# A change to a kernel

A Trainium2 kernel in Tile. Each change is traced through the code before it is run; then its result is given, and at the end why.

## The inputs

From the reference program:

~~~python
D_MODEL = 2048
BATCH = 1
SEQ = 256
DEPTH = 1
PLE_DIM = 256
EPS = 1e-6
SSM_HEAD_DIM = 64
SSM_INNER = D_MODEL
SSM_HEADS = SSM_INNER // SSM_HEAD_DIM
SSM_GROUPS = 4
SSM_STATE = 128
SSM_CONV = 4
SSM_CHUNK = 128
SSM_HPG = SSM_HEADS // SSM_GROUPS
SSM_CONV_CH = SSM_INNER + 2 * SSM_GROUPS * SSM_STATE
ATT_HEAD_DIM = 64
ATT_HEADS = D_MODEL // ATT_HEAD_DIM
ATT_KV_HEADS = ATT_HEADS // 4
ATT_REP = ATT_HEADS // ATT_KV_HEADS
ATT_INNER = ATT_HEADS * ATT_HEAD_DIM
ATT_KV_DIM = ATT_KV_HEADS * ATT_HEAD_DIM
WINDOW = 128
ROPE_THETA = 500000.0
ROPE_DIM = ATT_HEAD_DIM // 4
MIX_WIDTH = SSM_INNER + ATT_INNER
IN_WIDTH = SSM_INNER + SSM_CONV_CH + SSM_HEADS + ATT_INNER + 2 * ATT_KV_DIM
D_FF = 256 * ((8 * D_MODEL // 3 + 255) // 256)
FFN_CONV = 3
kernel_name = 'hymba_ssd_swa_convffn_ple'
~~~

The reference program's inputs, by name, type and shape:

~~~text
x: float32 [1, 256, 2048]
p: float32 [1, 1, 256, 256]
positions: int32 [1, 256]
attn_norm_g: float32 [1, 2048]
w_in: float32 [1, 2048, 8224]
conv_w: float32 [1, 4, 3072]
conv_b: float32 [1, 3072]
dt_bias: float32 [1, 32]
a_log: float32 [1, 32]
d_skip: float32 [1, 32]
ssm_norm_g: float32 [1, 2048]
q_norm_g: float32 [1, 64]
k_norm_g: float32 [1, 64]
sinks: float32 [1, 32]
w_out: float32 [1, 4096, 2048]
ffn_norm_g: float32 [1, 2048]
w_up: float32 [1, 2048, 11264]
ffn_conv_w: float32 [1, 3, 11264]
ffn_conv_b: float32 [1, 11264]
w_down: float32 [1, 5632, 2048]
ple_norm_g: float32 [1, 2048]
w_ple_gate: float32 [1, 2048, 2048]
w_ple_proj: float32 [1, 256, 2048]
ple_post_g: float32 [1, 2048]
~~~

## The kernel

This version passes the check below. Parts that the changes do not touch are left out, as marked.

~~~python
import math
from contextlib import ExitStack
from fractions import Fraction
import numpy as np
import concourse.bass as bass
import concourse.tile as tile
from concourse import mybir
from concourse._compat import with_exitstack
F32 = mybir.dt.float32
F32R = mybir.dt.float32r
I32 = mybir.dt.int32
U16 = mybir.dt.uint16
AF = mybir.ActivationFunctionType
ALU = mybir.AluOpType
AX = mybir.AxisListType
PSUM = bass.MemoryType.PSUM
P = 128
T = 256
NB = T // P
D = 2048
KT = D // P
EPS = 1e-6
NC = 512
# ... lines 24 to 30 stand in the diff
HALF = ROPE // 2
THETA = 500000.0
NEG = -3.0e38
DFF = 5632
NPAIR = DFF // NC
SEGS = [2, 2, 2, 2, 2, 1]
PI = Fraction("3.14159265358979323846264338327950288419716939937510582097494459230781640628620899")
ROUND = 12582912.0
def _parts(value, *bits):
    out = []
    for n in bits:
        head = Fraction(round(value * 2**n), 2**n)
        out.append(float(head))
        value -= head
    return out + [float(np.float32(float(value)))]
def _turns(value):
# ... lines 47 to 69 left out
):
    nc = tc.nc
    V, S, G, PE = nc.vector, nc.scalar, nc.gpsimd, nc.tensor
    lead = ctx.enter_context(tc.tile_pool(name="lead", bufs=1)).tile([P, 480], F32, tag="lead", name="lead")
    wp = ctx.enter_context(tc.tile_pool(name="wp", bufs=WB))
    act = ctx.enter_context(tc.tile_pool(name="act", bufs=1))
    const = ctx.enter_context(tc.tile_pool(name="const", bufs=1))
    small = ctx.enter_context(tc.tile_pool(name="small", bufs=2))
# ... lines 78 to 86 left out
    def sb(pool, shape, tag, dt=F32, bufs=None):
        kw = {} if bufs is None else {"bufs": bufs}
        size = math.prod(shape[1:]) * (2 if dt in (mybir.dt.bfloat16, U16) else 4)
        tags = sizes.setdefault(pool.id, {})
        tags[tag] = max(tags.get(tag, 0), -(-size // 32) * 32 * (bufs or pool.bufs))
        return pool.tile(shape, dt, tag=tag, name=nm(tag), **kw)
    def fill(pool):
        n = -sum(sizes[pool.id].values()) % LINE
        if n:
            G.memset(sb(pool, [P, n // 4], "fill", bufs=1), 0.0)
    def acc_pair():
        return [ps_acc.tile([P, NC], F32, tag=f"acc{b}", name=nm(f"acc{b}")) for b in range(NB)]
    def tr_tile():
        return ps_tr.tile([P, NC], F32, tag="tr", name=nm("tr"))
    def ms_tile():
        return ps_ms.tile([P, NC], F32, tag="ms", name=nm("ms"))
    hp = ctx.enter_context(tc.tile_pool(name="hp", bufs=1))
    hres = [sb(hp, [P, D], f"h{b}") for b in range(NB)]
    mix = ExitStack()
    yp_ = mix.enter_context(tc.tile_pool(name="yp", bufs=3))
# ... lines 107 to 119 left out
    first = [load_first(0, KW), load_first(1, KW)]
    ps = ms_tile()
    one = nc.const_aps.tensor(1.0, [P, NC], mybir.dt.bfloat16)
    for _ in range(8):
        PE.matmul(ps, lhsT=one[:, :P], rhs=one, start=True, stop=True)
    ident = sb(const, [P, P], "ident")
    V.memset(ident, 1.0)
    G.affine_select(out=ident, in_=ident, compare_op=ALU.is_equal, fill=0.0, base=0, pattern=[[-1, P]], channel_multiplier=1)
    triu = sb(const, [P, P], "triu")
    sel = sb(const, [64, 32], "sel")
    V.tensor_tensor(out=sel, in0=ident[:64, :32], in1=ident[:64, 32:64], op=ALU.add)
    V.memset(triu, 1.0)
    G.affine_select(out=triu, in_=triu, compare_op=ALU.is_ge, fill=0.0, base=0, pattern=[[1, P]], channel_multiplier=-1)
    band = sb(const, [P, 2 * P], "band")
    V.memset(band, 0.0)
    G.affine_select(out=band[:, :P], in_=band[:, :P], compare_op=ALU.is_gt, fill=NEG, base=0, pattern=[[1, P]], channel_multiplier=-1)
    G.affine_select(out=band[:, P:], in_=band[:, P:], compare_op=ALU.is_ge, fill=NEG, base=0, pattern=[[-1, P]], channel_multiplier=1)
# ... lines 137 to 141 left out
    scw = sb(const, [P, 24 * 5], "scw")
    rw = sb(const, [P, 256], "rows")
    dtb, alog, dsk, sink = (rw[:, i * 32 : (i + 1) * 32] for i in range(4))
    qg, kg_ = rw[:, 128:192], rw[:, 192:256]
    g_attn, g_ffn, g_ple, g_ssm = (gn[:, i * KT : (i + 1) * KT] for i in range(4))
    posi = sb(const, [P, NB], "posi", I32)
    def rstd(ss, n, cols, tag):
        t = sb(small, [P, cols], "rs_t")
        V.tensor_scalar(t, ss, 1.0 / n, EPS, op0=ALU.mult, op1=ALU.add)
        r = sb(small, [P, cols], tag)
        G.tensor_tensor(out=r, in0=t, in1=nhalf[:, :cols], op=ALU.pow)
        return r
    def split(src, hi, lo, scale=None):
        if scale is None:
            S.copy(hi, src)
            V.tensor_tensor(out=lo, in0=src, in1=hi.bitcast(F32), op=ALU.subtract)
        else:
            S.activation(out=hi, in_=src, func=AF.Copy, scale=scale)
            V.scalar_tensor_tensor(out=lo, in0=src, scalar=scale, in1=hi.bitcast(F32), op0=ALU.mult, op1=ALU.subtract)
    def load_w(src, kt=KW, pieces=1):
        w = sb(wp, [P, KW, NC], "w", bufs=WR)
        wh = sb(wp, [P, KW, NC], "wh", F32R)
        wl = sb(wp, [P, KW, NC], "wl", F32R)
        n = kt * NC // pieces
        w2, wh2, wl2 = (t.rearrange("p a b -> p (a b)") for t in (w, wh, wl))
        for i in range(pieces):
            s = slice(i * n, (i + 1) * n)
            nc.sync.dma_start(w2[:, s], src[:, s])
            split(w2[:, s], wh2[:, s], wl2[:, s])
        return wh, wl
    def products(acc, lhs, w, k0, kt, total, apart=False):
        wh, wl = w
        order = [(i, b) for i in range(kt) for b in range(NB)]
        if apart:
            order.sort(key=lambda ib: ib[1])
        for i, b in order:
            k = k0 + i
            hi, lo = lhs(k, b)
            PE.matmul(acc[b], lhsT=hi, rhs=wh[:, i, :], start=(k == 0), stop=False)
            PE.matmul(acc[b], lhsT=hi, rhs=wl[:, i, :], start=False, stop=False)
            PE.matmul(acc[b], lhsT=lo, rhs=wh[:, i, :], start=False, stop=(k == total - 1))
# ... lines 183 to 185 left out
    class Lhs:
        def __init__(self, pool, kt, tag):
            self.t = [
                (sb(pool, [P, KG, T], f"{tag}h{g}", F32R), sb(pool, [P, KG, T], f"{tag}l{g}", F32R))
                for g in range((kt + KG - 1) // KG)
            ]
        def part(self, k):
            h, l = self.t[k // KG]
            return h[:, k % KG, :], l[:, k % KG, :]
        def __call__(self, k, b):
            h, l = self.part(k)
            return h[:, b * P : (b + 1) * P], l[:, b * P : (b + 1) * P]
    def transpose_split(src, lhs, k0, gain=None):
        for half in range(2):
            tr = tr_tile().rearrange("p (a t) -> p a t", a=2)
            for i in range(2):
                f = half * 2 + i
                for b in range(NB):
                    PE.transpose(tr[:, i, b * P : (b + 1) * P], src[b][:, f * P : (f + 1) * P], ident)
            k = k0 + half * 2
            if gain is None:
                h, l = lhs.t[k // KG]
                j = k % KG
                split(tr, h[:, j : j + 2, :], l[:, j : j + 2, :])
            else:
                for i in range(2):
                    h, l = lhs.part(k + i)
                    split(tr[:, i, :], h, l, gain[:, k + i : k + i + 1])
    def conv_tile(ps, dst, taps, bias):
        n = len(taps)
        S.activation(out=dst, in_=ps, func=AF.Identity, scale=taps[n - 1], bias=bias)
        for s in range(1, n):
            V.scalar_tensor_tensor(
                out=dst[:, s:], in0=ps[:, : T - s], scalar=taps[n - 1 - s], in1=dst[:, s:], op0=ALU.mult, op1=ALU.add
# ... lines 220 to 245 stand in the diff
        return a.rearrange("p (a b) -> p a b", a=m)
    aT = Lhs(act, KT, "a")
    ssx = sb(small, [P, NB], "ssx", bufs=1)
    rx = sb(const, [P, NB], "rx")
    dtT = sb(small, [64, T], "hsq")
    acc_b, acc_c = acc_pair(), acc_pair()
    with xin_:
        wd = sb(xin, [P, KT, 32], "wd")
        dhl = sb(xin, [P, KT, 64], "dhl", F32R)
        for k in range(KT):
            w, xt = first[k] if k < len(first) else load_first(k)
            hi, lo = aT.part(k)
            if k == 0:
                V.tensor_scalar_mul(hi, xt, g_attn[:, :1])
                V.scalar_tensor_tensor(out=lo, in0=xt, scalar=g_attn[:, :1], in1=hi.bitcast(F32), op0=ALU.mult, op1=ALU.subtract)
            else:
                split(xt, hi, lo, g_attn[:, k : k + 1])
            wh = sb(wp, [P, KW, NC], "wh", F32R)
            wl = sb(wp, [P, KW, NC], "wl", F32R)
            for c in range(0, KW, 1 if k == 0 else KW):
                cs = slice(c, c + 1 if k == 0 else KW)
# ... lines 267 to 273 left out
            if k == 3:
                nc.sync.dma_start(wd, w_dt)
                nc.sync.dma_start(scw, ssm_cw)
                nc.sync.dma_start(rw, rows.partition_broadcast(P))
                nc.sync.dma_start(posi, pos)
                split(wd, dhl[:, :, :32], dhl[:, :, 32:])
            if k in (5, 9):
# ... lines 281 to 283 left out
                S.activation(out=xs, in_=hres[b], func=AF.Square, accum_out=ssx[:, b : b + 1])
        rx_ = rstd(ssx, D, NB, "rx_")
        V.tensor_copy(rx, rx_)
        ps = ms_tile()
        for k in range(KT):
            hi, lo = aT.part(k)
            if k:
                PE.matmul(ps[:32, :T], lhsT=dhl[:, k, :32], rhs=lo, start=False, stop=False)
            PE.matmul(ps[:64, :T], lhsT=dhl[:, k, :], rhs=hi, start=(k == 0), stop=(k == KT - 1))
# ... lines 293 to 303 stand in the diff
            V.tensor_tensor(out=hs, in0=hs, in1=acc[b], op=ALU.add)
    def next_lhs(lhs, ss, n, gain):
        for b in range(NB):
            sq = sb(small, [P, NC], "hsq")
            S.activation(out=sq, in_=hres[b][:, n * NC : (n + 1) * NC], func=AF.Square, accum_out=ss[:, b, n : n + 1])
        transpose_split([hres[b][:, n * NC : (n + 1) * NC] for b in range(NB)], lhs, 4 * n, gain)
    def finish_rstd(ss, tag):
        s1 = sb(small, [P, NB], "s1")
        V.tensor_reduce(out=s1, in_=ss, axis=AX.X, op=ALU.add)
        return rstd(s1, D, NB, tag)
    def project(lhs, w, i0, ni, after=None):
        for n in range(4):
            acc = acc_pair()
            gemm(acc, lhs, [w[i, n] for i in range(i0 * KG // KW, (i0 + ni) * KG // KW)])
            add_to_h(acc, n)
# ... lines 319 to 523 stand in the diff
                V.tensor_copy(posf, posi)
                ang = sb(rp, [P, NB, HALF], "ang")
                for j in range(HALF):
                    f = float(np.float32(THETA) ** np.float32(-2.0 * j / ROPE))
                    V.tensor_scalar_mul(ang[:, :, j], posf, f)
                n1, n2, kk, turn, mid, low = (sb(rp, [P, NB, HALF], t) for t in ("n1", "n2", "kk", "turn", "mid", "low"))
                def nearest(dst, src, scale):
                    V.tensor_scalar(dst, src, scale, ROUND, op0=ALU.mult, op1=ALU.add)
                    V.tensor_scalar_sub(dst, dst, ROUND)
                def add(dst, src, c):
                    V.scalar_tensor_tensor(out=dst, in0=src, scalar=c, in1=dst, op0=ALU.mult, op1=ALU.add)
                per_turn = 1.0 / (2.0 * math.pi)
                circle = _parts(2 * PI, 11, 24)
                rest = float(np.float32(circle[1] + circle[2]))
                f1, f2 = _turns(Fraction(2**13)), _turns(Fraction(2**24))
# ... lines 539 to 592 stand in the diff
    with tc.tile_pool(name="att_s", bufs=2) as as_, tc.tile_pool(name="att", bufs=2, reuse_waits="tile") as ap_, tc.tile_pool(name="ps_sc", bufs=1, space=PSUM) as ps_sc:
        qscaled = sb(as_, [P, HD], "qgs", bufs=1)
        V.tensor_scalar_mul(qscaled, qg, HD**-0.5)
        nsink = sb(as_, [P, 32], "nsink", bufs=1)
        V.tensor_scalar_mul(nsink, sink, -1.0)
        def turned(table, gain, tag):
            t = sb(as_, [P, NB, HALF], tag, bufs=1)
            V.tensor_tensor(out=t, in0=table, in1=gain.unsqueeze(1).to_broadcast([P, NB, HALF]), op=ALU.mult)
            return t
        qa, qc = qscaled[:, :HALF], qscaled[:, HALF:ROPE]
        qrope = [turned(t, g, f"qr{i}") for i, (t, g) in enumerate(((cos_t, qa), (sin_t, qc), (cos_t, qc), (sin_t, qa)))]
        krope = [cos_t, sin_t, cos_t, sin_t]
# ... lines 605 to 658 stand in the diff
                    for e in range(2):
                        es = slice(e * HD, (e + 1) * HD)
                        PE.matmul(
# ... lines 662 to 691 stand in the diff
                    for kb in range(b + 1):
                        for e in range(2):
                            PE.matmul(
                                v3(o[e * HD : (e + 1) * HD, kv * 2 * P : (kv + 1) * 2 * P], 2),
                                lhsT=v[kb][:, vs],
                                rhs=pT[e][:, :, kb, :],
                                start=(kb == 0),
# ... lines 699 to 726 stand in the diff
    rh = finish_rstd(ssh, "rh")
    mix.close()
    pp = ctx.enter_context(tc.tile_pool(name="pe", bufs=1))
    pe = [sb(pp, [P, D], f"pe{b}") for b in range(NB)]
    fcw = sb(pp, [P, 88 * 4], "fcw")
    nc.scalar.dma_start(fcw, ffn_cw)
    fill(pp)
    ph = sb(pp, [P, 2, T], "ph", F32R)
    pl = sb(pp, [P, 2, T], "pl", F32R)
    ssp = sb(small, [P, NB, 4], "ssp", bufs=1)
    pt_ = v3(pe[0][:, : 2 * T], 2)
    nc.scalar.dma_start(pt_, pT)
    split(pt_, ph, pl)
# ... lines 740 to 748 left out
                sq = sb(small, [P, NC], "hsq")
                S.activation(out=sq, in_=pc, func=AF.Square, accum_out=ssp[:, b, n : n + 1])
    with tc.tile_pool(name="ffn", bufs=2) as fp:
        def up(c):
# ... lines 753 to 755 left out
            for b in range(NB):
                u_ = sb(fp, [P, NC], f"u{b}", bufs=1)
                S.activation(out=u_, in_=acc[b], func=AF.Copy, scale=rh[:, b : b + 1])
                half = sb(fp, [P, 2 * NC], f"half{b}", U16, 1)
                G.tensor_copy(half.rearrange("p (a n) -> p a n", a=2), u_.bitcast(U16).rearrange("p (n a) -> p a n", a=2))
                flip = sb(fp, [P, 8, P], f"flip{b}", U16, 1)
# ... lines 762 to 790 left out
    with tc.tile_pool(name="ple", bufs=2) as lp:
# ... lines 792 to 809 left out
def _cols(w, c0, n=NC):
# ... lines 811 to 830 left out
    z0, x0, b0, c0, d0, q0 = 0, 2048, 4096, 4608, 5120, 5152
    k0, v0 = q0 + 2048, q0 + 2560
    order = [b0, c0]
# ... lines 834 to 863 left out
~~~

## The check

Each version is built for the chip and then run in the instruction-level simulator with its race detector on. The run must end, and the outputs must be finite and agree with the reference within bounds. A version can fail by a data race, a semaphore race, a deadlock, NaN or inf, wrong values, a read of memory that it has not written, or a refusal by the build. The simulator fills memory that was never written with NaN and refuses most reads of bytes that still belong to an earlier tile. Tile gives a tile its slot at its first write; tiles of one tag take their slots in the order in which the code first writes them, while other ready work may be reordered; a deadlock over slots is found when the kernel is built.

## Change 1, to the kernel above

~~~diff
--- before.py
+++ after.py
@@ -24,7 +24,7 @@
 KG = 4
 KW = 2
 WB = 4
-WR = 7
+WR = 6
 LINE = 512
 HD = 64
 ROPE = 16
@@ -220,26 +220,28 @@
             )
     def halves(t):
         return t.bitcast(U16).rearrange("p (n a) -> p a n", a=2)
-    def transposed(pool, n, put):
-        half = sb(pool, [P, 2, n], "half", U16)
-        put(half)
-        flip = sb(pool, [P, 2 * n // P, P], "flip", U16)
-        nc.sync.dma_start_transpose(flip, half.rearrange("p a n -> p (a n)"))
-        return flip
+    def turn(pool, half):
+        n = half.shape[1] * half.shape[2]
+        flip = sb(pool, [P, 2 * NC * NB // P, P], "flip", U16)
+        nc.sync.dma_start_transpose(flip[:, : n // P, :], half.rearrange("p a n -> p (a n)"))
+        return flip[:, : n // P, :].rearrange("p (a c) t -> p a c t", a=2)
     def together(dst, flip):
-        G.tensor_copy(dst.bitcast(U16).rearrange("p c (t a) -> p c t a", a=2), flip.rearrange("p (a c) t -> p c t a", a=2))
-    def flipped(pool, dst, n, put):
-        together(dst, transposed(pool, n, put))
+        G.tensor_copy(dst.bitcast(U16).rearrange("p c (t a) -> p c t a", a=2), flip.rearrange("p a c t -> p c t a"))
+    def half_tile(pool, n=NB * NC):
+        return sb(pool, [P, 2, NB * NC], "half", U16).rearrange("p a n -> p (a n)")[:, : 2 * n].rearrange("p (a n) -> p a n", a=2)
     def to_channels(pool, t):
-        flips = [
-            transposed(pool, NC, lambda half: G.tensor_copy(half, halves(t[:, b * NC : (b + 1) * NC]))) for b in range(NB)
-        ]
-        for b in range(NB):
-            together(v3(t, 4)[:, :, b * P : (b + 1) * P], flips[b])
+        half = half_tile(pool)
+        G.tensor_copy(half, halves(t))
+        flip = turn(pool, half)
+        yield 5
+        for b in range(NB):
+            together(v3(t, 4)[:, :, b * P : (b + 1) * P], flip[:, :, b * 4 : (b + 1) * 4])
     def convolve(src, dst, cw, ntap, c0):
         for f in range(4):
             w = cw[:, (c0 + f) * (ntap + 1) : (c0 + f + 1) * (ntap + 1)]
             conv_tile(src[:, f, :], dst[:, f, :], [w[:, j : j + 1] for j in range(ntap)], w[:, ntap : ntap + 1])
+            if f % 2:
+                yield 1
     def bc(a, n):
         return a.unsqueeze(2).to_broadcast([P, a.shape[1], n])
     def v3(a, m):
@@ -293,11 +295,9 @@
             if not k:
                 PE.matmul(ps[:32, :T], lhsT=dhl[:, k, :32], rhs=lo, start=False, stop=False)
         S.copy(dtT, ps[:64, :T])
-    def scaled(acc, pool):
-        t = sb(pool, [P, NB * NC], "xa")
+    def scaled(acc, t):
         for b in range(NB):
             S.activation(out=t[:, b * NC : (b + 1) * NC], in_=acc[b], func=AF.Copy, scale=rx[:, b : b + 1])
-        return t
     def add_to_h(acc, n):
         for b in range(NB):
             hs = hres[b][:, n * NC : (n + 1) * NC]
@@ -319,205 +319,257 @@
             if after:
                 after(n)
     held = {}
+    sleepers = {}
+    now = [0]
+    def spawn(chain, delay=1):
+        sleepers.setdefault(now[0] + delay, []).append(chain)
+    def wake():
+        for chain in sleepers.pop(now[0], []):
+            n = next(chain, 0)
+            if n:
+                spawn(chain, n)
+    def chunk(c, then):
+        n = KT // KW
+        acc = []
+        def step(s):
+            def products_of(w):
+                if s == 0:
+                    acc.extend(acc_pair())
+                products(acc, aT, w, s * KW, KW, KT, s == n - 1)
+                if s == n - 1:
+                    then(acc)
+            return products_of
+        return [(w_in[c, s], step(s)) for s in range(n)]
+    def output(*groups):
+        total = KG * len(groups)
+        n_s = 2 * len(groups)
+        ys_ = []
+        def adding(acc, n):
+            add_to_h(acc, n)
+            yield 0
+        def step(n, s, acc):
+            def products_of(w):
+                if not ys_:
+                    ys_.extend(held.pop(i) for i in groups)
+                if s == 0:
+                    acc.extend(acc_pair())
+                products(acc, lambda k, b: ys_[s // 2](k % KG, b), w, s * KW, KW, total, s == n_s - 1)
+                if s == n_s - 1:
+                    spawn(adding(acc, n))
+            return products_of
+        steps = []
+        for n in range(4):
+            acc = []
+            steps += [(w_out[groups[s // 2] * 2 + s % 2, n], step(n, s, acc)) for s in range(n_s)]
+        return steps
+    loaded, ready = {}, {}
+    def run(steps, until):
+        while now[0] < until:
+            i = now[0]
+            for k in range(len(loaded), min(i + WR + WB - 1, len(steps))):
+                loaded[k] = sb(wp, [P, KW, NC], "w", bufs=WR)
+                nc.sync.dma_start(loaded[k].rearrange("p a b -> p (a b)"), steps[k][0])
+            lows = []
+            for k in range(len(ready), min(i + WB, len(steps))):
+                wh = sb(wp, [P, KW, NC], "wh", F32R)
+                wl = sb(wp, [P, KW, NC], "wl", F32R)
+                S.copy(wh, loaded[k])
+                ready[k] = wh, wl
+                lows.append(k)
+            if i == 0:
+                for k in lows:
+                    V.tensor_tensor(out=ready[k][1], in0=loaded[k], in1=ready[k][0].bitcast(F32), op=ALU.subtract)
+                lows = []
+            steps[i][1](ready[i])
+            wake()
+            for k in lows:
+                V.tensor_tensor(out=ready[k][1], in0=loaded[k], in1=ready[k][0].bitcast(F32), op=ALU.subtract)
+            now[0] += 1
+    order = ctx.enter_context(ExitStack())
+    order.enter_context(tc.manual_schedule())
+    mid = mix.enter_context(tc.tile_pool(name="mid", bufs=2))
+    ssd_ = ExitStack()
+    sp = ssd_.enter_context(tc.tile_pool(name="ssd", bufs=1))
+    dp = ssd_.enter_context(tc.tile_pool(name="dram", bufs=1, space=bass.MemoryType.DRAM))
+    BT = sb(sp, [P, 4, T], "BT")
+    CT = sb(sp, [P, 4, T], "CT")
+    raw_b, raw_c = sb(sp, [P, NB * NC], "xa"), sb(sp, [P, 4, T], "xc").rearrange("p f t -> p (f t)")
+    scaled(acc_b, raw_b)
+    scaled(acc_c, raw_c)
+    def b_or_c(t, dst, c0):
+        yield from to_channels(mid, t)
+        yield 1
+        yield from convolve(v3(t, 4), dst, scw, 4, c0)
+        S.activation(out=dst, in_=dst, func=AF.Silu)
+    dt = sb(sp, [P, 64], "dt")
+    dt4 = dt.rearrange("p (g c h) -> p g c h", g=4, c=NB)
+    adt = sb(sp, [P, 64], "adt")
+    adt4 = adt.rearrange("p (g c h) -> p g c h", g=4, c=NB)
+    acs = sb(sp, [P, 64], "acs")
+    eacs = sb(sp, [P, 64], "eacs")
+    nacs = sb(sp, [P, 64], "nacs")
+    scr = dp.tile([64, P], F32, tag="scr", name="scr")
+    def steps_dt():
+        tr = tr_tile()
+        for b in range(NB):
+            PE.matmul(tr[:, b * 32 : (b + 1) * 32], lhsT=dtT[:, b * P : (b + 1) * P], rhs=sel, start=True, stop=True)
+        yield 1
+        u = sb(sp, [P, 4, NB, 8], "dt_u")
+        for b in range(NB):
+            V.scalar_tensor_tensor(
+                out=u[:, :, b, :], in0=v3(tr[:, b * 32 : (b + 1) * 32], 4), scalar=rx[:, b : b + 1], in1=v3(dtb, 4), op0=ALU.mult, op1=ALU.add
+            )
+        u = u.rearrange("p g c h -> p (g c h)")
+        e = sb(sp, [P, 64], "dt_e")
+        e1 = sb(sp, [P, 64], "dt_e1")
+        l1 = sb(sp, [P, 64], "dt_l1")
+        ea = sb(sp, [P, 32], "ea")
+        V.scalar_tensor_tensor(out=e, in0=u, scalar=-1.0, in1=u, op0=ALU.mult, op1=ALU.min)
+        S.activation(out=ea, in_=alog, func=AF.Exp)
+        S.activation(out=e, in_=e, func=AF.Exp)
+        yield 1
+        V.tensor_scalar_add(e1, e, 1.0)
+        S.activation(out=l1, in_=e1, func=AF.Ln)
+        V.scalar_tensor_tensor(out=e, in0=e1, scalar=-1.0, in1=e, op0=ALU.add, op1=ALU.subtract)
+        V.reciprocal(e1, e1)
+        V.tensor_tensor(out=e, in0=e, in1=e1, op=ALU.mult)
+        yield 1
+        V.scalar_tensor_tensor(out=dt, in0=u, scalar=0.0, in1=l1, op0=ALU.max, op1=ALU.add)
+        V.tensor_tensor(out=dt, in0=dt, in1=e, op=ALU.subtract)
+        for b in range(NB):
+            V.scalar_tensor_tensor(
+                out=adt4[:, :, b, :], in0=dt4[:, :, b, :], scalar=-1.0, in1=v3(ea, 4), op0=ALU.mult, op1=ALU.mult
+            )
+        yield 2
+        ps, ps2 = ms_tile(), ms_tile()
+        PE.matmul(ps[:, :64], lhsT=triu, rhs=adt, start=True, stop=True)
+        PE.matmul(ps2[:64, :P], lhsT=adt, rhs=triu, start=True, stop=True)
+        yield 1
+        acsT = sb(sp, [64, P], "acsT")
+        V.tensor_copy(acsT, ps2[:64, :P])
+        nc.sync.dma_start(scr, acsT)
+        V.tensor_copy(acs, ps[:, :64])
+        V.tensor_scalar_mul(nacs, acs, -1.0)
+        S.activation(out=eacs, in_=acs, func=AF.Exp)
+    segs, zts = {}, {}
+    def decays(g):
+        heads_ = [slice(g * 16 + c * 8, g * 16 + c * 8 + 8) for c in range(NB)]
+        seg = [sb(sp, [P, 8, P], f"seg{c}") for c in range(NB)]
+        for c in range(NB):
+            nc.sync.dma_start(seg[c], scr[heads_[c], :].partition_broadcast(P))
+        yield 2
+        dec = sb(sp, [P, 8], "dec")
+        V.tensor_tensor(out=dec, in0=seg[0][:, :, P - 1], in1=acs[:, heads_[0]], op=ALU.subtract)
+        S.activation(out=dec, in_=dec, func=AF.Exp)
+        for c in range(NB):
+            G.affine_select(
+                out=seg[c], in_=seg[c], compare_op=ALU.is_ge, fill=-1.0e30, base=0, pattern=[[0, 8], [1, P]], channel_multiplier=-1
+            )
+        yield 1
+        for c in range(NB):
+            for h in range(8):
+                i = heads_[c].start + h
+                S.activation(out=seg[c][:, h, :], in_=seg[c][:, h, :], func=AF.Exp, bias=nacs[:, i : i + 1])
+                if c and h == 3:
+                    yield 1
+            if not c:
+                yield 1
+        yield 2
+        cb, tr = tr_tile(), tr_tile()
+        for c in range(NB):
+            cs = slice(c * P, (c + 1) * P)
+            PE.matmul(cb[:, cs], lhsT=BT[:, g, cs], rhs=CT[:, g, cs], start=True, stop=True)
+        PE.transpose(tr[:, :P], BT[:, g, :P], ident)
+        yield 1
+        Bt = sb(sp, [P, P], "Bt")
+        S.copy(Bt, tr[:, :P])
+        for c in range(NB):
+            V.tensor_tensor(
+                out=seg[c], in0=seg[c], in1=cb[:, c * P : (c + 1) * P].unsqueeze(1).to_broadcast([P, 8, P]), op=ALU.mult
+            )
+            if not c:
+                yield 1
+        segs[g] = *seg, dec, Bt
+    def ssd_z(g, acc):
+        zts[g] = []
+        for b in range(NB):
+            z = sb(sp, [P, NC], f"z{b}")
+            S.activation(out=z, in_=acc[b], func=AF.Silu, scale=rx[:, b : b + 1])
+            zts[g].append(z)
+        yield 0
+    def ssd_x(g, acc):
+        xa = sb(sp, [P, NB * NC], "xa")
+        xb = [xa[:, b * NC : (b + 1) * NC] for b in range(NB)]
+        scaled(acc, xa)
+        yield from to_channels(mid, xa)
+        yield 1
+        xc = sb(sp, [P, 4, T], "xc")
+        yield from convolve(v3(xa, 4), xc, scw, 4, 4 * g)
+        S.activation(out=xc, in_=xc, func=AF.Silu)
+        half = half_tile(mid)
+        for b in range(NB):
+            G.tensor_copy(
+                half[:, :, b * NC : (b + 1) * NC].rearrange("p a (f t) -> p a f t", f=4),
+                xc[:, :, b * P : (b + 1) * P].bitcast(U16).rearrange("p f (t a) -> p a f t", a=2),
+            )
+        flip = turn(mid, half)
+        yield 5
+        together(v3(xa, 8), flip)
+        yield 1
+        y = sb(mid, [P, NB * NC], "y")
+        yb = [y[:, b * NC : (b + 1) * NC] for b in range(NB)]
+        Xd = [sb(sp, [P, NC], f"Xd{b}") for b in range(NB)]
+        skip = bc(dsk[:, g * 8 : (g + 1) * 8], HD)
+        seg, dec, Bt = segs[g][:2], segs[g][2], segs[g][3]
+        V.tensor_tensor(out=v3(Xd[0], 8), in0=v3(xb[0], 8), in1=bc(dt4[:, g, 0, :], HD), op=ALU.mult)
+        xe = sb(sp, [P, NC], "xe")
+        V.tensor_tensor(out=v3(xe, 8), in0=v3(Xd[0], 8), in1=bc(dec, HD), op=ALU.mult)
+        yield 1
+        V.tensor_tensor(out=v3(Xd[1], 8), in0=v3(xb[1], 8), in1=bc(dt4[:, g, 1, :], HD), op=ALU.mult)
+        V.tensor_tensor(out=v3(yb[0], 8), in0=v3(xb[0], 8), in1=skip, op=ALU.mult)
+        V.tensor_tensor(out=v3(yb[1], 8), in0=v3(xb[1], 8), in1=skip, op=ALU.mult)
+        st = tr_tile()
+        PE.matmul(st, lhsT=Bt, rhs=xe, start=True, stop=True)
+        yield 1
+        prev = sb(sp, [P, NC], "prev")
+        S.copy(prev, st)
+        yield 1
+        off = tr_tile()
+        yps = [ms_tile() for _ in range(NB)]
+        for c in range(NB):
+            for h in range(8):
+                hs = slice(h * HD, (h + 1) * HD)
+                PE.matmul(yps[c][:, hs], lhsT=seg[c][:, h, :], rhs=Xd[c][:, hs], start=True, stop=True)
+        PE.matmul(off, lhsT=CT[:, g, P : 2 * P], rhs=prev, start=True, stop=True)
+        yield 1
+        V.tensor_tensor(out=yb[0], in0=yb[0], in1=yps[0], op=ALU.add)
+        V.tensor_tensor(out=yb[1], in0=yb[1], in1=yps[1], op=ALU.add)
+        yield 1
+        t = sb(sp, [P, NC], "xe")
+        V.tensor_tensor(out=v3(t, 8), in0=v3(off, 8), in1=bc(eacs[:, g * 16 + 8 : g * 16 + 16], HD), op=ALU.mult)
+        V.tensor_tensor(out=yb[1], in0=yb[1], in1=t, op=ALU.add)
+        yield 1
+        ssy = sb(small, [P, NB], "ssy")
+        for b in range(NB):
+            V.tensor_tensor(out=yb[b], in0=yb[b], in1=zts[g][b], op=ALU.mult)
+            S.activation(out=zts[g][b], in_=yb[b], func=AF.Square, accum_out=ssy[:, b : b + 1])
+        yield 1
+        ry = rstd(ssy, NC, NB, "ry")
+        yield 1
+        for b in range(NB):
+            S.activation(out=yb[b], in_=yb[b], func=AF.Copy, scale=ry[:, b : b + 1])
+        yield 1
+        yield from to_channels(mid, y)
+        yield 1
+        yT = Lhs(yp_, KG, "y")
+        for f in range(4):
+            h, l = yT.part(f)
+            split(v3(y, 4)[:, f, :], h, l, g_ssm[:, 4 * g + f : 4 * g + f + 1])
+            if f == 1:
+                yield 1
+        held[g] = yT
     cos_t = sin_t = None
-    at = {}
-    step = [0]
-    def chunk(c, then):
-        acc = acc_pair()
-        n = KT // KW
-        for s in range(n):
-            products(acc, aT, load_w(w_in[c, s]), s * KW, KW, KT, s == n - 1)
-            if s == n - 1:
-                then(acc)
-            yield
-    def output(*groups):
-        ys_ = [held.pop(i) for i in groups]
-        total = KG * len(groups)
-        for n in range(4):
-            acc = acc_pair()
-            for s in range(2 * len(groups)):
-                yT = ys_[s // 2]
-                products(acc, lambda k, b: yT(k % KG, b), load_w(w_out[groups[s // 2] * 2 + s % 2, n]), s * KW, KW, total, s == 2 * len(groups) - 1)
-                if s == 2 * len(groups) - 1:
-                    add_to_h(acc, n)
-                yield
-    def run(part):
-        for _ in part:
-            if step[0] in at:
-                for event in at[step[0]]:
-                    event()
-            step[0] += 1
-    def plan(n, event):
-        at.setdefault(n, []).append(event)
-    order = ctx.enter_context(ExitStack())
-    order.enter_context(tc.manual_schedule(engines={PE.engine}))
-    with tc.tile_pool(name="ssd", bufs=1) as sp, tc.tile_pool(name="ssd2", bufs=2) as sp2, tc.tile_pool(name="dram", bufs=1, space=bass.MemoryType.DRAM) as dp:
-        BT = sb(sp, [P, 4, T], "BT")
-        CT = sb(sp, [P, 4, T], "CT")
-        raw = [scaled(acc, sp2) for acc in (acc_b, acc_c)]
-        for c, (t, dst) in enumerate(zip(raw, (BT, CT))):
-            to_channels(sp2, t)
-            convolve(v3(t, 4), dst, scw, 4, 16 + 4 * c)
-            S.activation(out=dst, in_=dst, func=AF.Silu)
-        dt = sb(sp, [P, 64], "dt")
-        dt4 = dt.rearrange("p (g c h) -> p g c h", g=4, c=NB)
-        adt = sb(sp, [P, 64], "adt")
-        adt4 = adt.rearrange("p (g c h) -> p g c h", g=4, c=NB)
-        acs = sb(sp, [P, 64], "acs")
-        eacs = sb(sp, [P, 64], "eacs")
-        nacs = sb(sp, [P, 64], "nacs")
-        scr = dp.tile([64, P], F32, tag="scr", name="scr")
-        def steps_dt():
-            tr = tr_tile()
-            for b in range(NB):
-                PE.matmul(tr[:, b * 32 : (b + 1) * 32], lhsT=dtT[:, b * P : (b + 1) * P], rhs=sel, start=True, stop=True)
-            u = sb(sp, [P, 4, NB, 8], "dt_u")
-            for b in range(NB):
-                V.scalar_tensor_tensor(
-                    out=u[:, :, b, :], in0=v3(tr[:, b * 32 : (b + 1) * 32], 4), scalar=rx[:, b : b + 1], in1=v3(dtb, 4), op0=ALU.mult, op1=ALU.add
-                )
-            u = u.rearrange("p g c h -> p (g c h)")
-            e = sb(sp, [P, 64], "dt_e")
-            e1 = sb(sp, [P, 64], "dt_e1")
-            l1 = sb(sp, [P, 64], "dt_l1")
-            V.scalar_tensor_tensor(out=e, in0=u, scalar=-1.0, in1=u, op0=ALU.mult, op1=ALU.min)
-            S.activation(out=e, in_=e, func=AF.Exp)
-            V.tensor_scalar_add(e1, e, 1.0)
-            S.activation(out=l1, in_=e1, func=AF.Ln)
-            V.scalar_tensor_tensor(out=e, in0=e1, scalar=-1.0, in1=e, op0=ALU.add, op1=ALU.subtract)
-            V.reciprocal(e1, e1)
-            V.tensor_tensor(out=e, in0=e, in1=e1, op=ALU.mult)
-            V.scalar_tensor_tensor(out=dt, in0=u, scalar=0.0, in1=l1, op0=ALU.max, op1=ALU.add)
-            V.tensor_tensor(out=dt, in0=dt, in1=e, op=ALU.subtract)
-            ea = sb(sp, [P, 32], "ea")
-            S.activation(out=ea, in_=alog, func=AF.Exp)
-            for b in range(NB):
-                V.scalar_tensor_tensor(
-                    out=adt4[:, :, b, :], in0=dt4[:, :, b, :], scalar=-1.0, in1=v3(ea, 4), op0=ALU.mult, op1=ALU.mult
-                )
-        def sums_dt():
-            ps = ms_tile()
-            PE.matmul(ps[:, :64], lhsT=triu, rhs=adt, start=True, stop=True)
-            V.tensor_copy(acs, ps[:, :64])
-            V.tensor_scalar_mul(nacs, acs, -1.0)
-            ps = ms_tile()
-            PE.matmul(ps[:64, :P], lhsT=adt, rhs=triu, start=True, stop=True)
-            acsT = sb(sp, [64, P], "acsT")
-            V.tensor_copy(acsT, ps[:64, :P])
-            nc.sync.dma_start(scr, acsT)
-            S.activation(out=eacs, in_=acs, func=AF.Exp)
-        segs, xds, ys, zts, sts = {}, {}, {}, {}, {}
-        def decays(g):
-            segs[g] = []
-            for c in range(NB):
-                hs = slice(g * 16 + c * 8, g * 16 + c * 8 + 8)
-                seg = sb(sp2, [P, 8, P], "seg")
-                nc.sync.dma_start(seg, scr[hs, :].partition_broadcast(P))
-                if c == 0:
-                    dec = sb(sp, [P, 8], "dec")
-                    V.tensor_tensor(out=dec, in0=seg[:, :, P - 1], in1=acs[:, hs], op=ALU.subtract)
-                    S.activation(out=dec, in_=dec, func=AF.Exp)
-                G.affine_select(
-                    out=seg, in_=seg, compare_op=ALU.is_ge, fill=-1.0e30, base=0, pattern=[[0, 8], [1, P]], channel_multiplier=-1
-                )
-                for h in range(8):
-                    i = g * 16 + c * 8 + h
-                    S.activation(out=seg[:, h, :], in_=seg[:, h, :], func=AF.Exp, bias=nacs[:, i : i + 1])
-                segs[g].append(seg)
-            segs[g].append(dec)
-        def decays_cb(g):
-            cb = tr_tile()
-            for c in range(NB):
-                cs = slice(c * P, (c + 1) * P)
-                PE.matmul(cb[:, cs], lhsT=BT[:, g, cs], rhs=CT[:, g, cs], start=True, stop=True)
-            tr = tr_tile()
-            PE.transpose(tr[:, :P], BT[:, g, :P], ident)
-            Bt = sb(sp, [P, P], "Bt")
-            S.copy(Bt, tr[:, :P])
-            segs[g].append(Bt)
-            for c in range(NB):
-                V.tensor_tensor(
-                    out=segs[g][c],
-                    in0=segs[g][c],
-                    in1=cb[:, c * P : (c + 1) * P].unsqueeze(1).to_broadcast([P, 8, P]),
-                    op=ALU.mult,
-                )
-        def ssd_x(g, acc):
-            t = scaled(acc, sp2)
-            to_channels(sp2, t)
-            xc = sb(sp, [P, 4, T], "xc")
-            convolve(v3(t, 4), xc, scw, 4, 4 * g)
-            S.activation(out=xc, in_=xc, func=AF.Silu)
-            y = sb(sp2, [P, NB * NC], "y")
-            Xd = []
-            for b in range(NB):
-                tb = t[:, b * NC : (b + 1) * NC]
-                flipped(
-                    sp2,
-                    v3(tb, 4),
-                    NC,
-                    lambda half: G.tensor_copy(
-                        half.rearrange("p a (f t) -> p a f t", f=4),
-                        xc[:, :, b * P : (b + 1) * P].bitcast(U16).rearrange("p f (t a) -> p a f t", a=2),
-                    ),
-                )
-                d = sb(sp, [P, NC], f"Xd{b}")
-                V.tensor_tensor(out=v3(d, 8), in0=v3(tb, 8), in1=bc(dt4[:, g, b, :], HD), op=ALU.mult)
-                Xd.append(d)
-            xds[g] = Xd
-            ys[g] = y
-            for b in range(NB):
-                V.tensor_tensor(
-                    out=v3(y[:, b * NC : (b + 1) * NC], 8),
-                    in0=v3(t[:, b * NC : (b + 1) * NC], 8),
-                    in1=bc(dsk[:, g * 8 : (g + 1) * 8], HD),
-                    op=ALU.mult,
-                )
-        def ssd_z(g, acc):
-            zts[g] = []
-            for b in range(NB):
-                z = sb(sp, [P, NC], f"z{b}")
-                S.activation(out=z, in_=acc[b], func=AF.Silu, scale=rx[:, b : b + 1])
-                zts[g].append(z)
-        def state(g):
-            xe = sb(sp, [P, NC], "xe")
-            V.tensor_tensor(out=v3(xe, 8), in0=v3(xds[g][0], 8), in1=bc(segs[g][2], HD), op=ALU.mult)
-            st = tr_tile()
-            PE.matmul(st, lhsT=segs[g][3], rhs=xe, start=True, stop=True)
-            prev = sb(sp, [P, NC], "prev")
-            S.copy(prev, st)
-            sts[g] = prev
-        def heads(g):
-            y = ys[g]
-            off = tr_tile()
-            yps = [ms_tile() for _ in range(NB)]
-            for c in range(NB):
-                for h in range(8):
-                    hs = slice(h * HD, (h + 1) * HD)
-                    PE.matmul(yps[c][:, hs], lhsT=segs[g][c][:, h, :], rhs=xds[g][c][:, hs], start=True, stop=True)
-            PE.matmul(off, lhsT=CT[:, g, P : 2 * P], rhs=sts[g], start=True, stop=True)
-            ssy = sb(sp2, [P, NB], "ssy")
-            for b in range(NB):
-                yb = y[:, b * NC : (b + 1) * NC]
-                V.tensor_tensor(out=yb, in0=yb, in1=yps[b], op=ALU.add)
-                if b:
-                    t = sb(sp, [P, NC], "xe")
-                    o = g * 16 + 8
-                    V.tensor_tensor(out=v3(t, 8), in0=v3(off, 8), in1=bc(eacs[:, o : o + 8], HD), op=ALU.mult)
-                    V.tensor_tensor(out=yb, in0=yb, in1=t, op=ALU.add)
-                V.tensor_tensor(out=yb, in0=yb, in1=zts[g][b], op=ALU.mult)
-                S.activation(out=zts[g][b], in_=yb, func=AF.Square, accum_out=ssy[:, b : b + 1])
-            ry = rstd(ssy, NC, NB, "ry")
-            for b in range(NB):
-                yb = y[:, b * NC : (b + 1) * NC]
-                S.activation(out=yb, in_=yb, func=AF.Copy, scale=ry[:, b : b + 1])
-            to_channels(sp2, y)
-            yT = Lhs(yp_, KG, "y")
-            for f in range(4):
-                h, l = yT.part(f)
-                split(v3(y, 4)[:, f, :], h, l, g_ssm[:, 4 * g + f : 4 * g + f + 1])
-            held[g] = yT
-        def rotary():
+    def rotary():
             nonlocal cos_t, sin_t
             with tc.tile_pool(name="rope", bufs=1) as rp:
                 posf = sb(rp, [P, NB], "posf")
@@ -539,54 +591,70 @@
                 nearest(n2, ang, 2.0**-24)
                 add(ang, n2, -(2.0**24))
                 nearest(n1, ang, 2.0**-13)
+                yield 1
                 add(ang, n1, -(2.0**13))
                 nearest(kk, ang, per_turn)
                 add(ang, kk, -circle[0])
                 add(ang, kk, -circle[1])
+                yield 1
                 V.tensor_scalar_mul(low, kk, -circle[2])
                 V.tensor_scalar_mul(turn, n1, f1[0])
                 nearest(kk, turn, 1.0)
                 V.tensor_tensor(out=turn, in0=turn, in1=kk, op=ALU.subtract)
+                yield 1
                 add(turn, n2, f2[0])
                 nearest(kk, turn, 1.0)
                 V.tensor_tensor(out=turn, in0=turn, in1=kk, op=ALU.subtract)
                 V.tensor_scalar_mul(mid, n1, f1[1])
+                yield 1
                 add(mid, n2, f2[1])
                 add(mid, n1, f1[2])
                 add(mid, n2, f2[2])
                 add(ang, turn, circle[0])
+                yield 1
                 add(low, turn, rest)
                 add(low, mid, 2.0 * math.pi)
                 nearest(kk, ang, per_turn)
                 add(ang, kk, -circle[0])
+                yield 1
                 add(low, kk, -rest)
                 V.tensor_tensor(out=ang, in0=ang, in1=low, op=ALU.add)
                 nearest(kk, ang, per_turn)
                 add(ang, kk, -circle[0])
+                yield 1
                 add(ang, kk, -rest)
                 V.tensor_scalar(ang, ang, 3.1415925, -3.1415925, op0=ALU.min, op1=ALU.max)
                 sin_t = sb(const, [P, NB, HALF], "sin")
                 S.activation(out=sin_t, in_=ang, func=AF.Sin)
                 V.scalar_tensor_tensor(out=kk, in0=ang, scalar=-1.0, in1=ang, op0=ALU.mult, op1=ALU.min)
+                yield 1
                 V.tensor_scalar_add(kk, kk, math.pi / 2)
                 cos_t = sb(const, [P, NB, HALF], "cos")
                 S.activation(out=cos_t, in_=kk, func=AF.Sin)
-        plan(2, steps_dt)
-        plan(8, sums_dt)
-        plan(18, rotary)
-        for g in range(4):
-            end = 8 + 16 * g
-            plan(end + 4, lambda g=g: decays(g))
-            plan(end + 9, lambda g=g: decays_cb(g))
-            plan(end + (20 if g == 3 else 18), lambda g=g: state(g))
-            plan(end + (22 if g == 3 else 20), lambda g=g: heads(g))
-        for g in range(4):
-            run(chunk(2 + 2 * g, lambda acc: ssd_x(g, acc)))
-            run(chunk(3 + 2 * g, lambda acc: ssd_z(g, acc)))
-        run(output(0))
-        first_q = []
-        run(chunk(12, first_q.append))
-        fill(const)
+    steps = []
+    for g in range(4):
+        steps += chunk(2 + 2 * g, lambda acc, g=g: spawn(ssd_x(g, acc)))
+        steps += chunk(3 + 2 * g, lambda acc, g=g: spawn(ssd_z(g, acc), 3))
+        spawn(decays(g), 8 + 16 * g + 2)
+    steps += output(0)
+    ssd_steps = len(steps) + KT // KW
+    first_q = []
+    later = {}
+    def q(j):
+        return chunk(12 + j, (lambda acc: spawn(later["queries"](j, acc))) if j else first_q.extend)
+    steps += q(0)
+    steps += chunk(10, lambda acc: spawn(later["keys"](acc)))
+    steps += chunk(11, lambda acc: spawn(later["load_v"](acc)))
+    steps += q(1) + q(2) + output(1, 2) + q(3) + output(3, 4)
+    for i in range(5, 8):
+        steps += output(i)
+    spawn(steps_dt(), 0)
+    spawn(b_or_c(raw_b, BT, 16), 0)
+    spawn(b_or_c(raw_c, CT, 20), 4)
+    spawn(rotary(), 34)
+    run(steps, ssd_steps)
+    ssd_.close()
+    fill(const)
     ms_.close()
     hT = Lhs(act, KT, "a")
     ssh = sb(small, [P, NB, 4], "ssh", bufs=1)
@@ -605,54 +673,73 @@
         kgain = sb(as_, [P, HD], "kgs", bufs=1)
         V.tensor_copy(kgain[:, :ROPE], kg_[:, :ROPE])
         V.tensor_tensor(out=kgain[:, ROPE:], in0=kg_[:, ROPE:], in1=qscaled[:, ROPE:], op=ALU.mult)
-        def norm_rope(acc, b, rope, gain=None):
-            r = sb(ap_, [P, NC], "qkr")
-            S.activation(out=r, in_=acc[b], func=AF.Copy, scale=rx[:, b : b + 1])
-            n = sb(small, [P, NC], "hsq")
-            S.activation(out=n, in_=r, func=AF.Square)
-            ss = sb(as_, [P, 8], "ss8")
-            V.tensor_reduce(out=ss, in_=v3(n, 8), axis=AX.X, op=ALU.add)
-            rs = rstd(ss, HD, 8, "rs8")
-            r3 = v3(r, 8)
-            V.tensor_tensor(out=r3, in0=r3, in1=bc(rs, HD), op=ALU.mult)
-            if gain is not None:
-                G.tensor_tensor(out=r3, in0=r3, in1=gain.unsqueeze(1).to_broadcast([P, 8, HD]), op=ALU.mult)
-            a, c_ = r3[:, :, :HALF], r3[:, :, HALF:ROPE]
-            t = [sb(as_, [P, 8, HALF], f"rot{i}", bufs=1) for i in range(4)]
-            for i, u_ in enumerate((a, c_, c_, a)):
-                G.tensor_tensor(out=t[i], in0=u_, in1=rope[i][:, b, :].unsqueeze(1).to_broadcast([P, 8, HALF]), op=ALU.mult)
-            G.tensor_tensor(out=a, in0=t[0], in1=t[1], op=ALU.subtract)
-            G.tensor_tensor(out=c_, in0=t[2], in1=t[3], op=ALU.add)
-            return r
+        def norm_rope(acc, rope, gain, put):
+            r, ss, rs = [], [], []
+            for b in range(NB):
+                r.append(sb(ap_, [P, NC], "qkr"))
+                S.activation(out=r[b], in_=acc[b], func=AF.Copy, scale=rx[:, b : b + 1])
+                n = sb(small, [P, NC], "hsq")
+                S.activation(out=n, in_=r[b], func=AF.Square)
+                yield 1
+                ss.append(sb(as_, [P, 8], "ss8"))
+                V.tensor_reduce(out=ss[b], in_=v3(n, 8), axis=AX.X, op=ALU.add)
+                rs.append(rstd(ss[b], HD, 8, "rs8"))
+            yield 1
+            for b in range(NB):
+                r3 = v3(r[b], 8)
+                V.tensor_tensor(out=r3, in0=r3, in1=bc(rs[b], HD), op=ALU.mult)
+                if gain is not None:
+                    G.tensor_tensor(out=r3, in0=r3, in1=gain.unsqueeze(1).to_broadcast([P, 8, HD]), op=ALU.mult)
+                a, c_ = r3[:, :, :HALF], r3[:, :, HALF:ROPE]
+                t = [sb(as_, [P, 8, HALF], f"rot{i}", bufs=1) for i in range(4)]
+                for i, u_ in enumerate((a, c_, c_, a)):
+                    G.tensor_tensor(out=t[i], in0=u_, in1=rope[i][:, b, :].unsqueeze(1).to_broadcast([P, 8, HALF]), op=ALU.mult)
+                G.tensor_tensor(out=a, in0=t[0], in1=t[1], op=ALU.subtract)
+                G.tensor_tensor(out=c_, in0=t[2], in1=t[3], op=ALU.add)
+                put(b, r[b])
+                yield 1
         qTs = {}
         def queries(j, acc):
+            flips = []
+            def put(b, n):
+                half = half_tile(mid, NC)
+                G.tensor_copy(half, halves(n))
+                flips.append(turn(mid, half))
+            yield from norm_rope(acc, qrope, None, put)
+            yield 3
             qTs[j] = []
             for b in range(NB):
-                n = norm_rope(acc, b, qrope)
                 qT = sb(ap_, [P, 4, P], f"qT{b}")
-                flipped(ap_, qT, NC, lambda half: G.tensor_copy(half, halves(n)))
+                together(qT, flips[b])
                 qTs[j].append(qT)
+                yield 1
         kT = sb(ap_, [P, 8, T], "kT", bufs=1)
         def keys(acc):
+            flips = []
+            def put(b, n):
+                half = half_tile(mid)
+                h5 = half.rearrange("p a (h e d) -> p a h e d", h=8, e=2)
+                for e in range(2):
+                    G.tensor_copy(h5[:, :, :, e, :], halves(n).rearrange("p a (h d) -> p a h d", h=8))
+                flips.append(turn(mid, half))
+            yield from norm_rope(acc, krope, kgain, put)
+            yield 4
             for b in range(NB):
-                n = norm_rope(acc, b, krope, kgain)
-                def twice(half):
-                    h5 = half.rearrange("p a (h e d) -> p a h e d", h=8, e=2)
-                    for e in range(2):
-                        G.tensor_copy(h5[:, :, :, e, :], halves(n).rearrange("p a (h d) -> p a h d", h=8))
-                flipped(ap_, kT[:, :, b * P : (b + 1) * P], 2 * NC, twice)
+                together(kT[:, :, b * P : (b + 1) * P], flips[b])
+                yield 1
         v = []
         def load_v(acc):
             for b in range(NB):
                 t = sb(ap_, [P, NC], f"v{b}", bufs=1)
                 S.activation(out=t, in_=acc[b], func=AF.Copy, scale=rx[:, b : b + 1])
                 v.append(t)
+            yield 0
+        later.update(queries=queries, keys=keys, load_v=load_v)
         probs = {}
         def scores(j, b, kvs):
             W = (b + 1) * P
             m = 2 * len(kvs)
             qT = qTs[j][b]
-            s = sb(ap_, [P, 2 * m, W], f"s{b}", bufs=2 + b)
             sc = ps_sc.tile([P, 2, 2 * NC // (2 * W), W], F32, tag="sc", name=nm("sc"))
             for kv in kvs:
                 for i in range(2):
@@ -662,30 +749,43 @@
                             sc[:, e, (kv - kvs[0]) * 2 + i, :], lhsT=qT[es, kv * 2 + i, :], rhs=kT[es, 2 * j + kv, :W], start=True, stop=True
                         )
             sc = sc.rearrange("p e m w -> p (e m) w")
+            yield 1
+            if b:
+                s = sb(ap_, [P, 2 * m, W], "s1", bufs=3)
+            else:
+                s = v3(sb(mid, [P, NB * NC], "y"), 2 * m)
             V.tensor_tensor(out=s, in0=sc, in1=band[:, 2 * P - W :].unsqueeze(1).to_broadcast([P, 2 * m, W]), op=ALU.add)
             h0 = j * 8 + kvs[0] * 4
             def pairs(a):
                 return a[:, h0 : h0 + 2 * m].rearrange("p (m e) -> p e m", e=2)
             nm_ = sb(as_, [P, 2 * m], "nm")
             V.tensor_reduce(out=nm_, in_=s, axis=AX.X, op=ALU.max, negate=True)
+            yield 1
             V.tensor_tensor(out=v3(nm_, 2), in0=v3(nm_, 2), in1=pairs(nsink), op=ALU.min)
+            es_ = sb(as_, [P, 2 * m], "es")
+            V.tensor_tensor(out=v3(es_, 2), in0=v3(nm_, 2), in1=pairs(sink), op=ALU.add)
             den = sb(as_, [P, 2 * m], "den")
+            S.activation(out=es_, in_=es_, func=AF.Exp)
             for h in range(2 * m):
                 S.activation(out=s[:, h, :], in_=s[:, h, :], func=AF.Exp, bias=nm_[:, h : h + 1], accum_out=den[:, h : h + 1])
-            es_ = sb(as_, [P, 2 * m], "es")
-            V.tensor_tensor(out=v3(es_, 2), in0=v3(nm_, 2), in1=pairs(sink), op=ALU.add)
-            S.activation(out=es_, in_=es_, func=AF.Exp)
+            yield 2
             V.tensor_tensor(out=den, in0=den, in1=es_, op=ALU.add)
             V.reciprocal(den, den)
             V.tensor_tensor(out=s, in0=s, in1=bc(den, W), op=ALU.mult)
+            yield 1
             p = s.rearrange("p h w -> p (h w)")
-            flipped(ap_, p.rearrange("p (c t) -> p c t", t=P), 2 * m * W, lambda half: S.copy(half, halves(p)))
+            half = half_tile(mid)
+            S.copy(half, halves(p))
+            flip = turn(mid, half)
+            yield 4
+            together(p.rearrange("p (c t) -> p c t", t=P), flip)
             for kv in kvs:
                 probs[j, b, kv] = [s[:, e * m + (kv - kvs[0]) * 2 :, :][:, :2].rearrange("p h (k t) -> p h k t", t=P) for e in range(2)]
         def values(j):
-            yT = Lhs(yp_, KG, "y")
+            os_ = []
             for b in range(NB):
                 o = tr_tile()
+                os_.append(o)
                 for kv in range(2):
                     pT = probs.pop((j, b, kv))
                     vs = slice((2 * j + kv) * HD, (2 * j + kv + 1) * HD)
@@ -699,28 +799,26 @@
                                 stop=(kb == b),
                                 skip_group_check=True,
                             )
+            yield 1
+            yT = Lhs(yp_, KG, "y")
+            for b in range(NB):
                 hi, lo = (t[:, :, b * P : (b + 1) * P] for t in yT.t[0])
-                split(v3(o, 4), hi, lo)
+                split(v3(os_[b], 4), hi, lo)
             held[4 + j] = yT
-        base = step[0] - 8
-        for j, first, value in ((0, (30, 33, 36), 50), (1, (43, 46, 51), 65), (2, (58, 61, 66), 79), (3, (75, 77, 80), 93)):
+        base = ssd_steps - KT // KW - now[0]
+        for j, first, value in ((0, (30, 34, 38), 48), (1, (43, 47, 52), 62), (2, (56, 60, 65), 75), (3, (74, 77, 80), 90)):
             for n, (b, kvs) in zip(first, ((0, (0, 1)), (1, (0,)), (1, (1,)))):
-                plan(base + n, lambda j=j, b=b, kvs=kvs: scores(j, b, kvs))
-            plan(base + value, lambda j=j: values(j))
+                spawn(scores(j, b, kvs), base + n)
+            spawn(values(j), base + value)
+        def next_hT(n):
+            next_lhs(hT, ssh, n, g_ffn)
+            yield 0
         for n in range(3):
-            plan(base + 98 + 2 * n, lambda n=n: next_lhs(hT, ssh, n, g_ffn))
-        def q(j):
-            return chunk(12 + j, lambda acc: queries(j, acc))
-        queries(0, first_q.pop())
-        run(chunk(10, keys))
-        run(chunk(11, load_v))
-        run(q(1))
-        run(q(2))
-        run(output(1, 2))
-        run(q(3))
-        run(output(3, 4))
-        for i in range(5, 8):
-            run(output(i))
+            spawn(next_hT(n), base + 98 + 2 * n + 1)
+        spawn(queries(0, first_q), 0)
+        run(steps, len(steps))
+        wake()
+        assert not sleepers
         fill(as_)
         next_lhs(hT, ssh, 3, g_ffn)
     order.close()
~~~

### Trace

1. The diff, hunk by hunk.
   - `WR` goes from 7 to 6: the ring of tag "w".
   - The transpose helpers change to `half_tile` and `turn`, with tags "half" and "flip" taken from a passed pool. `to_channels` and `convolve` become generators.
   - `scaled` writes into a given tile.
   - `spawn`, `wake`, `chunk`, `output` and `run` are rewritten around a flat list of steps.
   - `tc.manual_schedule(engines={PE.engine})` becomes `tc.manual_schedule()`.
   - Pool `mid` (bufs=2) is added and the SSD code is split by yields. `rotary` is a generator.
   - The attention chains are split by yields. Tag "s0" becomes "y" of `mid`, "s1" has bufs=3, and the start numbers are retuned.

2. Step numbers. `chunk` has KT // KW = 8 steps. Four groups of x and z chunks take 0-63, `output(0)` 64-71, `q(0)` 72-79, keys 80-87, v 88-95, `q(1)` 96-103, `q(2)` 104-111. `output(1, 2)` has n_s = 4 for each of 4 n: 112-127. Then come `q(3)` 128-135, `output(3, 4)` 136-151 and three outputs to 175. `ssd_steps` is 72 + 8 = 80, so `base` is 80 - 8 - 80 = -8, and an event of number n wakes at step 72 + n.

3. Does the weight ring close? At step 0 loads 0-8 are issued into 6 slots; load 6 needs tile 0 released. Its readers are `S.copy(wh, loaded[k])` and the subtraction under `if i == 0`, on other engines and independent of loads 6-8, so the sync queue only stalls. At step i ≥ 1, load i+8 takes the slot of i+2, whose subtraction was written at step i-1. The `wh` of i+3 takes the slot of i-1, read by PE one step before. The ring closes by itself.

4. Does closing `ssd_` at step 80 cut a live tile of group 3? `ssd_x(3)` starts at 56. Its offsets are turn 0, together 5, convolution 6 and 7, turn 8, together 13, Xd 14, `yps` 17, the z product 20, the scale 22, `to_channels(mid, y)` 23, together 28, splits 29 and 30. The last reads of `sp` fall at 76 and of the "ms" tiles at 74; what remains uses `mid` and `yp_`. `segs[3]` is set at 67, before 70. Closed.

5. "flip" has two slots. Group 3 holds one 79-84, and `queries(0)` turns at 83 and 84. The group-3 chain entered `sleepers[84]` at step 79, ahead of the query chain, so its `together` is written first. At 107-108 three flips overlap: scores 107-111, q1 107-112 and 108-113. The third transpose stalls the sync queue until the Pool copy of step 111. That copy needs only the transpose of 107, and weights for steps up to 116 are already requested, so the queue resumes.

6. Other rings. Tag "y": s0 tiles live 103-120, 116-134, 129-147, 147-162; the third finds the first released. Tag "s1" first writes are 107, 111, 120, 125, 133, 138, 150, 153 with releases at 120, 120, 134, 134, 147, 147; three slots suffice. `held` entries appear before their use: 38 for 64, 121 for 136, 135 for 152, 148 for 160, 163 for 168.

7. `yp_` has bufs=3, and every `Lhs(yp_, KG, "y")` takes one slot each of tags "yh0" and "yl0". Group 0 is written from 37 and last read at 71. Group 1 is written from 53, group 2 from 69, group 3 from 85 in group 0's slot. `values(0)` runs its matmuls at 72 + 48 = 120, then `yield 1`, and at 121 creates the fifth pair and runs `split(v3(os_[b], 4), hi, lo)`.

8. Which slot is free at 121? Group 3 is read from 136 on, group 2 through 127. Group 1 is read by `products(acc, lambda k, b: ys_[s // 2](k % KG, b), ...)` at s = 0 and 1 of each n: 112-113, 116-117, 120-121 and, last, 124-125. All three are live, so the fifth pair must wait for group 1, hence for the PE products of step 125.

9. Can PE reach step 125? The line `for k in range(len(ready), min(i + WB, len(steps)))` at i = 121 ends at k = 124, so `wh` of step 125 is written by `S.copy(wh, loaded[k])` at i = 122. That copy stands on ScalarE behind the `S.copy(hi, src)` of step 121. The Trainium skill states that ScalarE's queue is strict FIFO, so a waiting head holds the copy behind it.

10. Does ScalarE keep the written order? `manual_schedule(engines={PE.engine})` formerly fixed PE alone, leaving ScalarE's work free to move past the waiting split. The argument-free call drops that limit, and the staging of ScalarE and VectorE work by yields fits order on all engines. The cycle is then: split on ScalarE at 121 → release of group 1 → PE step 125 → `wh` 125 → ScalarE at 122, behind that split. VectorE has the same knot: the `lo` write of 121 stands before its subtractions for k = 124 and 125.

11. Could the old placement have hidden this? The old event was at 72 + 50 = 122 with the same three buffers, and only PE was ordered; the old `values` matmuls write PSUM only, so PE never waited on the pair there. The fault comes from full ordering.

12. Weighing. The rings of "w", "flip", "y" and "s1" hold, and the early close of `ssd_` holds. The `yp_` ring closes a cycle independent of timing, found when slots are assigned. The one uncertain point is what the argument-free call orders. The forecast is a deadlock at build time.

Verdict before the run: it deadlocks (chance of passing: 10 in 100).

### Result

The version deadlocked.

~~~text
DeadlockException: Deadlock detected!
Tile yh0_822_3952 (needed by I-3954, InstTensorCopy from kernel.py::156) is waiting for a slot of tag 'yh0' of pool 'yp' (bufs=3); all of that tag's slots are held by yh0_396_2074, yh0_483_2514, yh0_594_2966.
Tile w_827_3970 (needed by I-3971, InstDMACopy from kernel.py::371) is waiting for a slot of tag 'w' of pool 'wp' (bufs=6); all of that tag's slots are held by w_782_3772, w_795_3813, w_800_3844, w_803_3862, w_807_3889, w_819_3935.
If the tiles on a line above must be live at the same time, raise bufs= for their tag or give some of them another tag.
  line 958, in kernel: with tile.TileContext(nc, schedule_with_timeline_sim=True) as tc:
~~~

## Trying a fix

Steps 7 to 10 found it: yh0_822, written by the split (I-3954) of step 121, waits while groups 1, 2 and 3 hold yh0_396, yh0_483 and yh0_594. Moving both late writers mends it: values(2) repeats the slip, splitting at 148 while group 3 is read through 149.

~~~diff
--- before.py
+++ after.py
@@ -807,5 +807,5 @@
             held[4 + j] = yT
         base = ssd_steps - KT // KW - now[0]
-        for j, first, value in ((0, (30, 34, 38), 48), (1, (43, 47, 52), 62), (2, (56, 60, 65), 75), (3, (74, 77, 80), 90)):
+        for j, first, value in ((0, (30, 34, 38), 52), (1, (43, 47, 52), 62), (2, (56, 60, 65), 76), (3, (74, 77, 80), 90)):
             for n, (b, kvs) in zip(first, ((0, (0, 1)), (1, (0,)), (1, (1,)))):
                 spawn(scores(j, b, kvs), base + n)
~~~

The splits fall at 125 and 149, each written after the products that free its pair, so their reads and weight copies come first. No memory is added. The score tiles live longer: the fourth "s1" is written at 125, after the matmuls of 124, and the eighth at 153, after 148. held[4] and held[6] still precede 136 and 160. A cycle in another ring, masked so far, is the remaining risk. Chance of passing: 82 in 100.

The patched version passed the check.

The run confirms that moving both starts passes the check; the patched version was not run on a chip. The move of j = 0 cures the cycle. The move of j = 2 was not tested alone, and "values(2) repeats the slip" is false: the weights for step 149 are written at 146, before 148, so likely only a stall. Given up: earlier matmuls and splits, by four steps and one. Another place: four buffers for `yp_`, but only if other tiles give up the memory: as the kernel stands, the fourth pair does not fit.

## Why change 1 failed

The rule, from the message and the code: a first write must not stand ahead, in fixed order, of work that its slot's release needs. A reader later in the written order on another engine is not enough for a cycle; something that it needs, here its weights, must also be held up behind the waiting write. The earlier kernel ordered PE alone through `engines={PE.engine}`, so ScalarE and VectorE work was free to pass a waiting split.

On a chip. The build stops while the instructions are being ordered, so no program exists and nothing reaches a chip.

The trace in hindsight. The forecast of a deadlock was right. Steps 7 to 10 decided it: three `yp_` buffers, a fifth pair at 121, group 1 read through 125, and ScalarE and VectorE work written behind the split. Step 10 rested on a guess about what the argument-free `manual_schedule()` orders; the reported cycle fits full ordering, which settles the doubt left in step 12. Step 9's case through 125 holds, but the knot is met one step sooner, at 124, through the VectorE subtraction that step 10 names. The patched version passed, so the check found no second fault behind the first.

To carry over. When a change fixes the written order of more engines, or moves a first write in such an order, check each tile ring at that write: neither the last use of the tile that holds the slot nor anything that this use waits for may be held up behind the waiting write. Here the weights' copy and subtraction were.
